# A change to a kernel

A Trainium2 kernel in raw Bass. Each change is traced through the code before it is run; then its result is given, and at the end why.

## The inputs

From the reference program:

~~~python
D_MODEL = 1024
BATCH = 1
SEQ = 512
DEPTH = 2
GRID_W = 64
CTX_LEN = 256
N_MIXERS = 2
CHUNK_A = 128
D_A = 2 * D_MODEL
GROUPS_A = 8
RET_HEADS = 4
RET_DK = D_MODEL // RET_HEADS
RET_DV = 2 * RET_DK
RET_CHUNK = 128
QK_W = RET_HEADS * RET_DK
V_W = RET_HEADS * RET_DV
B_IN_W = 2 * QK_W + 3 * V_W
ROPE_BASE = 10000.0
D_FF = 4 * D_MODEL
LN_EPS = 1e-5
DN_ALPHA = (2 * DEPTH) ** 0.25
DN_BETA = (8 * DEPTH) ** -0.25
N_A_LAYERS = (DEPTH + 1) // 2
N_B_LAYERS = DEPTH // 2
kernel_name = 'hybrid_gmlp_retention_deepnorm_dit'
_drawn_inputs = setup_inputs
def setup_inputs(seed: int = 0) -> dict:
    key = jax.random.key(seed)
    ks = jax.random.split(key, 26)
    f32 = jnp.float32
    def nrm(k, shape, scale=1.0):
        return jax.random.normal(k, shape, f32) * scale
    h_idx = jnp.arange(RET_HEADS, dtype=f32)
    decay_base = -(5.0 + h_idx) * jnp.log(2.0)
    return {
        'x': nrm(ks[0], (BATCH, SEQ, D_MODEL)),
        'c': nrm(ks[1], (BATCH, D_MODEL)),
        'ctx': nrm(ks[2], (BATCH, CTX_LEN, D_MODEL)),
        'c_ctx': nrm(ks[3], (D_MODEL,)),
        'ada_w': nrm(ks[4], (DEPTH, D_MODEL, 6 * D_MODEL), D_MODEL ** -0.5),
        'ada_b': nrm(ks[5], (DEPTH, 6 * D_MODEL), 0.02),
        'ln1_g': 1.0 + nrm(ks[6], (DEPTH, D_MODEL), 0.02),
        'ln1_b': nrm(ks[7], (DEPTH, D_MODEL), 0.02),
        'ln2_g': 1.0 + nrm(ks[8], (DEPTH, D_MODEL), 0.02),
        'ln2_b': nrm(ks[9], (DEPTH, D_MODEL), 0.02),
        'ffn_w1': nrm(ks[10], (DEPTH, D_MODEL, D_FF), D_MODEL ** -0.5),
        'ffn_w2': nrm(ks[11], (DEPTH, D_FF, D_MODEL), D_FF ** -0.5 * DN_BETA),
        'a_w_in': nrm(ks[12], (N_A_LAYERS, D_MODEL, 2 * D_A), D_MODEL ** -0.5),
        'a_b_in': nrm(ks[13], (N_A_LAYERS, 2 * D_A), 0.02),
        'a_ln_g': 1.0 + nrm(ks[14], (N_A_LAYERS, D_A), 0.02),
        'a_ln_b': nrm(ks[15], (N_A_LAYERS, D_A), 0.02),
        'a_w_s': nrm(ks[16], (N_A_LAYERS, GROUPS_A, CHUNK_A, CHUNK_A), CHUNK_A ** -0.5),
        'a_b_s': 1.0 + nrm(ks[17], (N_A_LAYERS, GROUPS_A, CHUNK_A), 0.02),
        'a_w_out': nrm(ks[18], (N_A_LAYERS, D_A, D_MODEL), D_A ** -0.5 * DN_BETA),
        'b_w_in': nrm(ks[19], (N_B_LAYERS, D_MODEL, B_IN_W), D_MODEL ** -0.5),
        'b_decay': jnp.broadcast_to(decay_base, (N_B_LAYERS, 2, RET_HEADS)) + nrm(ks[20], (N_B_LAYERS, 2, RET_HEADS), 0.05),
        'b_w_out': nrm(ks[21], (N_B_LAYERS, V_W, D_MODEL), V_W ** -0.5 * DN_BETA),
    }
def setup_inputs(seed=0):
    import zlib
    import numpy as np
    out = dict(_drawn_inputs(seed))
    spreads = {}
    factors = {'a_b_in': 8.0, 'a_ln_g': 8.0, 'a_ln_b': 8.0, 'a_b_s': 8.0}
    for name, (base, spread) in spreads.items():
        noise = np.random.default_rng([zlib.crc32(name.encode()), seed]).standard_normal(out[name].shape)
        drawn = base * np.exp(spread * noise) if base else spread * noise
        out[name] = jnp.asarray(drawn.astype(out[name].dtype))
    for name, factor in factors.items():
        out[name] = (out[name] * factor).astype(out[name].dtype)
    return out
~~~

## The kernel

This version passes the check below. Parts that the changes do not touch are left out, as marked.

~~~python
import math
from contextlib import ExitStack
import concourse.bass as bass
from concourse import mybir
F32 = mybir.dt.float32
F32R = mybir.dt.float32r
ACT = mybir.ActivationFunctionType
ALU = mybir.AluOpType
P = 128
D = 1024
KC = D // P
LAT, CTX = 4, 2
# ... lines 13 to 20 left out
CH = 4
PIECES_A = 2048 // 512
PIECES_F = 4096 // 512
UNIT = 1024
RAW, SPL = 4, 2
# ... lines 26 to 59 left out
def _mod(group, units, rows=None):
    return [(f"rows{group}", rows, "A") if n == KC - 1 else (f"mod{group}.{n}", None, None) for n in units]
# ... lines 62 to 83 left out
for _x in range(len(CHUNKS)):
    _V0 += _mod(_x, range(KC), 6) + [(f"cols{_x}", 7, "D")]
    if _x in (2, 4, 5):
        _V0 += [(f"unit{[2, 4, 5].index(_x)}", None, None)]
# ... lines 88 to 108 left out
PHASES = [
    ("v0", 1, _V0, dict(units=4, stage=2 * KC, full=2 * KC)),
    ("v", 2, _V, dict(units=4)),
    ("vz", 1, _VZ, dict(units=4)),
    ("rowsum", 1, [("rs0", 4, "A"), ("rs1", 5, "A")], {}),
    ("gmlpa", 1, _GMLP + _DOWN0, dict(units=8, stage=2 * CH, full=2 * CH, add=2 * TILES0)),
    ("gmlp", PIECES_A - 2, _GMLP + _DOWN0M,
     dict(units=8, stage=2 * CH, full=2 * CH, add=2 * TILES0)),
    ("gmlpz", 1, _GMLP + _blocks(LN_ORDER["ln0a"], 4, HALF1["gmlpz"], TILES0 - 1, "ln0a"),
     dict(units=8, stage=2 * CH, full=2 * CH, add=2 * TILES0)),
    ("ln0a", 1, _ln("ln0a"), dict(stage=2 * KC)),
    ("ffn0a", 1, [(x[0], 5, "A") if x[0] == "up1.0" else x for x in _UPS] + _DOWN0, dict(units=8, stage=2 * CH, full=2 * CH, add=2 * TILES0)),
    ("ffn0", PIECES_F - 2, _UPS + _DOWN0M, dict(units=8, stage=2 * CH, full=2 * CH, add=2 * TILES0,
                                                         mods=1)),
    ("ffn0z", 1, _UPS + _blocks(LN_ORDER["ln0b"], 4, HALF1["ffn0z"], TILES0 - 1, "ln0b"),
     dict(units=8, stage=2 * CH, full=2 * CH, add=2 * TILES0, mods=1)),
    ("ln0b", 1, _ln("ln0b"), dict(stage=2 * KC)),
    ("heads", HEADS - 1, _HEAD + _down(LAT, 16), dict(units=20, stage=18, full=16, add=2 * LAT)),
    ("headz", 1, _HEAD + _blocks(LN_ORDER["ln1a"], 16, HALF1["headz"], 1, "ln1a"),
     dict(units=20, stage=18, full=16, add=2 * LAT)),
    ("ln1a", 1, _ln("ln1a"), dict(stage=2 * KC)),
    ("ffn1a", 1, _FFN1 + _down(LAT, 4), dict(units=8, stage=CH, full=CH, add=2 * LAT)),
    ("ffn1", PIECES_F - 2, _STRASSEN, dict(units=8, splits=CH + NPROD, stage=NPROD)),
    ("ffn1z", 1, _FFN1 + [(f"down{h}.{t}", t + LAT * h, "D") for t in range(LAT) for h in range(2)]
     + [(f"down2.{LAT - 1}", 4, "D")],
     dict(units=8, stage=CH, full=CH)),
# ... lines 135 to 141 left out
PER = {}
for _n, _t, _s, _k in PHASES:
    PER[_n] = dict(step=len(_s), A=sum(s[2] == "A" for s in _s), D=sum(s[2] == "D" for s in _s), units=0, mods=0,
                   stage=0, full=0, add=0)
    PER[_n].update(_k)
    PER[_n].setdefault("splits", PER[_n]["units"])
BASE = {}
_sum = dict.fromkeys(PER["v"], 0)
for _n in ORDER:
    BASE[_n] = dict(_sum)
# ... lines 152 to 154 left out
def count(kind, phase, i, j):
    return i * PER[phase][kind] + (BASE[phase][kind] + j + 1)
def before(kind, phase, i=0):
    return i * PER[phase][kind] + BASE[phase][kind]
def step_of(phase, i, label):
    return count("step", phase, i, [s[0] for s in STEPS[phase]].index(label))
# ... lines 161 to 163 left out
def drained(phase, i, label):
    steps = STEPS[phase]
    at = [s[0] for s in steps].index(label)
    who = steps[at][2]
    mine = [s[0] for s in steps if s[2] == who]
    for order in OTHER_ORDER.get(phase, ()):
        if label in order:
            first = min(mine.index(x) for x in order)
            return who, count(who, phase, i, first + order.index(label))
    return who, count(who, phase, i, mine.index(label))
def implied(phase, label):
    if phase.startswith("ffn0") and label in ("up0.0", "up0.1") or phase == "ffn1" and label in ("up2.0", "up3.0"):
        return False
    return phase.startswith("ffn") and label.startswith("up") or phase in ("heads", "headz") and label in ("q0", "q1", "k0", "k1")
def occupants(phase, i, label):
    steps = STEPS[phase]
    at = [s[0] for s in steps].index(label)
# ... lines 181 to 185 left out
    if not (isinstance(i, int) and i == 0) and not implied(phase, label):
        same = [s for s in steps if s[1] == bank][-1]
        who, value = drained(phase, i, same[0])
        found.append((who, value - PER[phase][who]))
        if isinstance(i, int):
            return found
    for p in reversed(ORDER[:ORDER.index(phase)]):
# ... lines 193 to 197 left out
def build(nc, w_units, mod0_units, mod1_units, xT_d, x_d, ctx_d, cols_d, cvec_d, wsT_d, bs_d, bv_d, ln_d, decay_d, dist_d, rope_d,
          small_d, out_d):
    keep = ExitStack()
    with keep:
        def sem(name):
            return keep.enter_context(nc.semaphore(name))
        def sb(name, shape, dt=F32, scope=keep):
            return scope.enter_context(nc.sbuf_tensor(name, shape, dt))
        hT_hi = sb("hT_hi", [P, KC, TOK0], F32R)
        hT_lo = sb("hT_lo", [P, KC, TOK0], F32R)
        raw = sb("raw", [P, RAW, UNIT])
# ... lines 209 to 289 left out
        scr = sb("scr", [P, TILES0, TOKL], scope=in_heads)
        gs = sb("gs", [P, LAT, DV], scope=in_heads)
        y = sb("y", [P, LAT, DV], scope=in_heads)
        dec = sb("dec", [P, 2, 768], scope=in_heads)
        rope = sb("rope", [P, 2, TOKL], scope=in_heads)
        in_heads.close()
        lnbc1 = sb("lnbc1", [P, 2, D], scope=layer1)
        in_v1 = [sb(f"in_v1_{x}", [P, UNIT], F32R, layer1) for x in ("hi", "lo")]
        ln_st1 = sb("ln_st1", [P, 6, 2 * P], scope=layer1)
        sb("pad2", [P, 512], scope=layer1)
        xw1_hi = sb("xw1_hi", [P, 3, UNIT], F32R, layer1)
        xw1_lo = sb("xw1_lo", [P, 3, UNIT], F32R, layer1)
        in_scr = [sb(f"in_scr_{x}", [P, UNIT], F32R, layer1) for x in ("hi", "lo")]
        acc = sb("acc", [P, 5, 2, 512], scope=layer1)
        sraw = sb("sraw", [P, 4, 512], scope=layer1)
        layer1.close()
        at_sums = ExitStack()
        sb("pad5", [P, 2 * PW + 2 * D + 2 * UNIT], scope=at_sums)
        wsum = sb("wsum", [P, 4, UNIT], scope=at_sums)
        at_sums.close()
        bank = [keep.enter_context(nc.psum_tensor(f"bank{b}", [P, 512], F32)) for b in range(8)]
        w_in = [sem(f"w_in{s}") for s in range(RAW)]
        unit0_in = sem("unit0_in")
        unit0_hi = sem("unit0_hi")
        unit0_lo = sem("unit0_lo")
        h0_full = sem("h0_full")
# ... lines 316 to 323 stand in the diff
        combined = sem("combined")
        fold_mul = sem("fold_mul")
        folded = [sem(f"folded{t}") for t in range(LAT)]
        const_in = sem("const_in")
        cvec_in = sem("cvec_in")
        rope_in = sem("rope_in")
        xT_in = [sem(f"xT_in{x}") for x in range(len(CHUNKS))]
        mode_in = [[sem(f"mode_in{x}_{g}") for g in range(len(MOD_LOADS[x]))] for x in range(EIGHTHS)]
        modq_in = [sem(f"modq_in{s}") for s in range(2 * SLOTS_M0)]
        sel_ready = sem("sel_ready")
        res_in = sem("res_in")
        bv_in = sem("bv_in")
        lnbc_in = sem("lnbc_in")
        dec_in = sem("dec_in")
        out_done = sem("out_done")
        hi_done = sem("hi_done")
        lo_done = sem("lo_done")
        pe_step = sem("pe_step")
        act_drain = sem("act_drain")
        dve_drain = sem("dve_drain")
        stage_full = sem("stage_full")
        stage_hi = sem("stage_hi")
        stage_lo = sem("stage_lo")
        sc_zero = sem("sc_zero")
        sc_ready = sem("sc_ready")
        col_ready = sem("col_ready")
# ... lines 350 to 392 left out
        def unit_in(phase, i, k):
            u = BASE[phase]["units"] + k
            value = 16 * (u // RAW + 1) + i * (16 * PER[phase]["units"] // RAW)
            if u % RAW == 1:
                value -= 16 * (i if phase == "ffn1" else PIECES_F - 2 if phase == "ffn1z" else 0)
            return u % RAW, value
        xw0 = [(xw0_hi[:, n, :], xw0_lo[:, n, :]) for n in range(3)]
        xw1 = [(xw1_hi[:, n, :], xw1_lo[:, n, :]) for n in range(3)]
        XW = {"gmlpz": {5 + n: xw0[n] for n in range(3)}, "ffn0z": {5 + n: xw0[n] for n in range(3)},
              "headz": {17 + n: xw1[n] for n in range(3)},
              "ffn1z": {0: [x[:, :] for x in in_scr], 1: (w_hi[:, 1, :], w_lo[:, 1, :]), 2: (w_hi[:, 0, :], w_lo[:, 0, :]),
                        3: [x[:, :] for x in in_v1], 4: [x[:, :] for x in in_scr], 5: xw1[0], 6: xw1[1], 7: xw1[2]},
              "ffn0a": {1: [x[:, :] for x in in_macc], 2: [x[:, :] for x in in_mod1]},
              "heads": {1: [x[:, :] for x in in_mod1], 2: [x[:, :] for x in in_macc]},
              "ffn1a": {1: [x[:, :] for x in in_v1], 2: [x[:, :] for x in in_scr], 3: xw1[1]}}
        LAST = ("gmlpz", "ffn0z", "headz", "ffn1z")
        EARLY_UNITS = (2, 3), (4,), (5,), (6, 7)
        GATED = (4,), (5,), (6, 7), ()
        def halves_of(phase, k, i=0):
            if phase == "ffn1":
                return block_slots[(3, 0, 1, 2)[k % 4]]
            if isinstance(i, int) and i == 0 and k in XW.get(phase, ()):
                return XW[phase][k]
            s = (BASE[phase]["units"] + k + sum(ORDER.index(z) < ORDER.index(phase) for z in LAST)) % SPL
            return w_hi[:, s, :], w_lo[:, s, :]
        block_slots = [(w_hi[:, 1, :], w_lo[:, 1, :]), (w_hi[:, 0, :], w_lo[:, 0, :]), [x[:, :] for x in in_v1],
                       [x[:, :] for x in in_scr]]
        BLOCK_END = [f"up{c}.0" for c in range(CH)] + [f"q{q}.1" for q, _, _ in PRODUCTS]
        B11, B12, B22, B21 = range(4)
        T3, T1, T2, T4 = range(4)
        S3, S1, S2, S4 = range(4)
# ... lines 424 to 431 stand in the diff
        a12, a22 = gy[:, :, 0:256], gy[:, :, 256:512]
        s_of = [two(sraw[:, x, :]) for x in range(4)]
        OPERANDS = [a11, s_of[S3], a12, a22, s_of[S1], s_of[S2], s_of[S4]]
        def operand_halves(n):
            if n < 4:
                return two(pa_hi[:, n * 512:(n + 1) * 512]), two(pa_lo[:, n * 512:(n + 1) * 512])
            at = slice(2 * (n - 4), 2 * (n - 4) + 2)
            return hT_hi[:, at, TOKL:TOK0], hT_lo[:, at, TOKL:TOK0]
        def block_used(p, n):
            if n >= CH:
                return step_of("ffn1", p, BLOCK_END[n - 4])
            if p:
                return step_of("ffn1", p - 1, ("q5.1", "q6.1", "q3.1", "q4.1")[n])
            return step_of("ffn1a", 0, UNIT_END["ffn1a"][(2, 6, 7, 1)[n]])
        def ln_stage(phase, m, w):
            if m < 2:
                return stage[:, m, 0:w]
            if phase == "ln1a":
                return ln_st1[:, m - 2, 0:w]
            return ln_st0[:, m - 2, 0:w]
        def mod_done(phase, i, g, n):
            return step_of(phase, i, f"rows{g}" if n == KC - 1 else f"mod{g}.{n}")
        BASE_RES = {"start": 0, "ln0a": TILES0, "ln0b": 2 * TILES0, "ln1a": 2 * TILES0 + LAT,
                    "ln1b": 2 * TILES0 + 2 * LAT}
        BASE_STAT = {"v": 0, "ln0a": TILES0, "ln0b": 2 * TILES0, "heads": 3 * TILES0,
                     "ln1a": 3 * TILES0 + 8 * HEADS, "ln1b": 3 * TILES0 + 8 * HEADS + LAT}
# ... lines 458 to 499 left out
        def _(sp):
            def weights(u, i=0, per=0):
                if u >= RAW:
                    sp.wait_ge(lo_done, i * per + (u - RAW + 1))
                sp.dma_start(raw[:, u % RAW, :], w_units[i * per + u]).then_inc(w_in[u % RAW], 16)
# ... lines 505 to 542 left out
            sp.dma_start(raw[:, 0, 0:512], w_units[0, :, 0:512]).then_inc(unit0_in, 16)
            load_xT(0)
            for x in range(1, EIGHTHS):
                load_eighth(sp, x, 0)
                load_eighth(sp, x, 1)
                if x == 1:
                    sp.dma_start(raw[:, 0, 512:UNIT], w_units[0, :, 512:UNIT]).then_inc(w_in[0], 16)
# ... lines 550 to 573 left out
            at = BASE["gmlpa"]["units"]
# ... lines 575 to 591 left out
            at = BASE["ffn0a"]["units"]
# ... lines 593 to 602 left out
            def piece(p, units):
                for k in range(8):
                    weights(at + k, p, 8)
                    for n in units.get(k, ()):
# ... lines 607 to 615 left out
            with nc.sync.Fori(0, PIECES_F - 2) as i:
                piece(i, {1: (0, 1), 2: (2, 3), 3: (4, 5), 4: (6, 7)})
            sp.wait_ge(res_base, BASE_RES["ln0a"] + TILES0)
            load_lnbc(lnbc0, 2)
            piece(PIECES_F - 2, {0: (0, 1, 2), 1: (3, 4), 2: (5, 6), 3: (7,)})
            sp.wait_ge(dve_drain, drained("ffn0z", 0, "cols0")[1])
            sp.dma_start(rope[:, :, :], rope_d).then_inc(rope_in, 16)
            store_gate(2, 1, 2, 1)
            store_gate(3, 1, 5, 1)
            sp.wait_ge(rows_out, 96)
            sp.wait_ge(dve_drain, drained("ffn0z", 0, f"down1.{LAT - 1}")[1])
            load_gate(2, 1)
            def weights_from(first, n):
                with nc.sync.Fori(0, n // RAW) as i:
                    for k in range(RAW):
                        weights(first + k, i, RAW)
                for k in range(n // RAW * RAW, n):
                    weights(first + k)
            at = BASE["ffn1a"]["units"] + 2
            weights_from(BASE["heads"]["units"] + RAW, at - BASE["heads"]["units"] - RAW)
            weights(at)
            weights(at + 1)
            sp.wait_ge(pe_step, step_of("headz", 0, "ob0"))
            load_lnbc(lnbc1, 4)
            sp.wait_ge(dve_drain, drained("headz", 0, "down1.0")[1])
            load_gate(3, 1)
            for u in range(at + 2, at + 10):
# ... lines 643 to 655 stand in the diff
                    sp.wait_ge(res_base, BASE_RES["ln1a"] + LAT)
                    load_lnbc(lnbc1, 6)
                for x in range(4):
                    sp.wait_ge(lo_done, split + x + 1)
                    load(at + 9 if x == B12 else at + CH + UNIT_OF[x], x)
# ... lines 661 to 672 stand in the diff
                sp.wait_ge(lo_done, before("splits", "ffn1z") + k + 1)
                load(BASE["ffn1z"]["units"] + CH + k, k)
            def store(t, c):
                sp.dma_start(out_d[t * P:(t + 1) * P, c], res_lat[:, t, c]).then_inc(out_done, 16)
            for t in range(2):
                sp.wait_ge(out_ready, t + 1)
                store(t, slice(0, D))
            for h in range(2):
                sp.wait_ge(out_ready, 3 + h)
                store(2, slice(h * 512, (h + 1) * 512))
            for n, at in enumerate(LAST_PARTS[LAT - 1][:2]):
                sp.wait_ge(out_last, n + 1)
                store(LAT - 1, at)
            sp.wait_ge(out_done, 16 * (LAT + 3))
        @block.tensor
        def _(pe):
            def free(phase, i, label):
                for who, value in occupants(phase, i, label):
                    pe.wait_ge(DRAIN[who], value)
            def mm3(out, s_hi, s_lo, m_hi, m_lo, first, last):
                nc.tensor.matmul(out, s_hi, m_hi, start=first, stop=False)
                nc.tensor.matmul(out, s_hi, m_lo, start=False, stop=False)
                return nc.tensor.matmul(out, s_lo, m_hi, start=False, stop=last)
            def feature_unit(phase, i, k, groups, fresh=None):
                pe.wait_ge(lo_done, before("splits", phase, i) + (k + 1))
                hi, lo = halves_of(phase, k, i)
                for label, a, b in groups:
                    free(phase, i, label)
                    out = bank[dict((x[0], x[1]) for x in STEPS[phase])[label]][:, 0:b - a]
                    for kc in range(KC):
                        if fresh:
                            pe.wait_ge(stage_lo, before("stage", fresh[0]) + (KC if b > fresh[1] else 0) + kc + 1)
# ... lines 705 to 708 left out
            def token_units(phase, i, k0, name, tiles, between=()):
                between = dict(between)
                for q in range(4):
                    k = k0 + q
                    pe.wait_ge(lo_done, before("splits", phase, i) + (k + 1))
# ... lines 714 to 729 left out
            def down(phase, i, k0, tiles, a_hi, a_lo, ready, late=None, rows=None, columns=None):
                for half in range(2):
                    for q in range(2):
                        k = k0 + 2 * half + q
                        pe.wait_ge(lo_done, before("splits", phase, i) + (k + 1))
# ... lines 735 to 779 left out
            def down_blocks(phase, k0, order, a_hi, a_lo, ready, ln_phase=None, late=None, rows=None, columns=None):
                banks = dict((x[0], x[1]) for x in STEPS[phase])
                seen = set()
                def part(t, half, q):
                    k = k0 + 2 * half + q
                    if k not in seen:
                        seen.add(k)
                        pe.wait_ge(lo_done, before("splits", phase) + (k + 1))
# ... lines 788 to 826 left out
            def mods(x, units=range(KC)):
                if 0 in units:
                    free("v0", 0, f"rows{x}")
                for n in units:
# ... lines 831 to 880 left out
            def high_first(phase, ln_phase, first, other, rest=()):
                banks = dict((x[0], x[1]) for x in STEPS[phase])
                def part(k, group, g, pair, low):
# ... lines 884 to 886 left out
                    if pair == 0 and not low:
                        pe.wait_ge(lo_done, before("splits", phase) + k + 1)
                        free(phase, 0, label)
                    pe.wait_ge(stage_lo if low else stage_hi, before("stage", ln_phase) + KC * g + 2 * pair + 2)
# ... lines 891 to 905 left out
                part(1, other, 0, 0, False)
                part(1, other, 0, 1, False)
# ... lines 908 to 910 left out
                part(1, other, 0, 2, False)
                part(1, other, 0, 0, True)
                ln(ln_phase, 1, range(4, KC))
                part(1, other, 0, 1, True)
                part(1, other, 0, 3, False)
                part(0, first, 0, 3, True).then_inc(pe_step, 1)
                part(1, other, 0, 2, True)
# ... lines 918 to 922 left out
                part(1, other, 0, 3, True).then_inc(pe_step, 1)
# ... lines 924 to 934 left out
            def opening(kc, tiles, kinds):
# ... lines 936 to 938 left out
                for t in tiles:
                    tt = slice(t * P, (t + 1) * P)
                    for kind in kinds:
                        if t == 0 and kind < 2:
# ... lines 943 to 946 left out
                            else:
                                pe.wait_ge((hi_done, lo_done)[kind], k + 1)
# ... lines 949 to 1017 left out
            def ffn0(phase, p, first=False):
# ... lines 1019 to 1023 left out
                def rows():
                    pe.wait_ge(mod_used, PIECES_F * KC if phase == "ffn0z" else p * KC + KC)
# ... lines 1026 to 1039 left out
            with nc.tensor.Fori(0, PIECES_F - 2) as p:
# ... lines 1041 to 1106 left out
            def first_units():
# ... lines 1108 to 1120 left out
                def both(g, pair, low):
                    pe.wait_ge(stage_lo if low else stage_hi, before("stage", "ln1a") + KC * g + 2 * pair + 2)
                    for k in range(2):
                        part(g, k, pair, low)
                for k in range(2):
                    pe.wait_ge(lo_done, before("units", "ffn1a") + (k + 1))
# ... lines 1127 to 1136 left out
                for k in range(2):
                    for pair in range(KC // 2):
                        pe.wait_ge(stage_lo, before("stage", "ln1a") + KC + 2 * pair + 2)
                        last = part(1, k, pair, True)
                    last.then_inc(pe_step, 1)
            def last_blocks(ready):
                banks = dict((x[0], x[1]) for x in STEPS["ffn1z"])
                seen = set()
                def part(t, n, cs):
                    at = LAST_PARTS[t][n]
                    for c in cs:
                        k = CH + 2 * (at.start // 512) + c // 2
                        if k not in seen:
                            seen.add(k)
                            pe.wait_ge(lo_done, before("splits", "ffn1z") + (k + 1))
# ... lines 1152 to 1170 left out
            def ffn1(phase, p, first=False):
# ... lines 1172 to 1182 left out
            def strassen(p):
                for c in range(CH):
                    feature_unit("ffn1", p, c, [(f"up{c}.0", 0, TOKL)])
                for n, (q, b, opens) in enumerate(PRODUCTS):
                    pe.wait_ge(lo_done, before("splits", "ffn1", p) + CH + n + 1)
                    pe.wait_ge(stage_lo, count("stage", "ffn1", p, n))
                    hi, lo = halves_of("ffn1", CH + n, p)
                    a_hi, a_lo = operand_halves(n)
                    for t in range(2):
                        free("ffn1", p, f"q{q}.{t}")
# ... lines 1193 to 1202 left out
            ffn1("ffn1a", 0, True)
            for p in range(PIECES_F - 2):
                strassen(p)
            ffn1("ffn1z", 0)
        @block.scalar
        def _(act):
            def split_hi(phase, i, k, used):
                if isinstance(i, int) and count("units", phase, i, k) > TOTAL["units"]:
                    return
                s, value = unit_in(phase, i, k)
                if phase == "ffn1z" and k >= CH:
                    act.wait_ge(gated, k - CH + 1)
                else:
                    act.wait_ge(w_in[s], value)
                if used is not None:
                    act.wait_ge(pe_step, used)
                nc.scalar.activation(halves_of(phase, k, i)[0], raw[:, s, :], ACT.Copy).then_inc(hi_done, 1)
            def stage_split(phase, i, j, out, width):
                q = BASE[phase]["stage"] + j
                src = stage[:, q % 2, 0:width]
                if len(out.shape) == 3:
                    src = src.rearrange("p (a b) -> p a b", a=out.shape[1])
                nc.scalar.activation(out, src, ACT.Copy).then_inc(stage_hi, 1)
            def used_unit(phase, i, k):
                return step_of(phase, i, UNIT_END[phase][k])
            def block_hi(p, n):
                if p == PIECES_F - 2:
# ... lines 1230 to 1236 stand in the diff
                    act.wait_ge(w_in[s], value)
                    src = raw[:, s, :]
                act.wait_ge(pe_step, block_used(p, n))
                nc.scalar.activation(halves_of("ffn1", n, p)[0], src, ACT.Copy).then_inc(hi_done, 1)
            def operand_hi(p, n):
                if n in (0, 2, 3):
                    act.wait_ge(dve_drain, drained("ffn1", p, "up1.0" if n == 0 else "up3.0")[1])
                else:
                    act.wait_ge(s_sum, 4 * p + {1: S3, 4: S1, 5: S2, 6: S4}[n] + 1)
                nc.scalar.activation(operand_halves(n)[0], OPERANDS[n], ACT.Copy).then_inc(stage_hi, 1)
            def strassen(p):
                def relu(c):
                    act.wait_ge(pe_step, step_of("ffn1", p, f"up{c}.0"))
                    if c > 1:
                        act.wait_ge(dve_drain, drained("ffn1", p, f"up{c - 2}.0")[1])
                    nc.scalar.activation(rbuf[:, c % 2, :], bank[(6, 7, 2, 3)[c]][:, :], ACT.Relu).then_inc(relu_done, 1)
                block_hi(p, 2)
                block_hi(p, 3)
                relu(0)
                block_hi(p, 4)
                relu(1)
                block_hi(p, 5)
                operand_hi(p, 0)
                operand_hi(p, 1)
                relu(2)
# ... lines 1262 to 1281 left out
            def ln(phase):
# ... lines 1283 to 1291 left out
                for g, (t0, t1) in enumerate(LN_GROUPS[phase]):
                    v, w = (0 if t0 < LAT else 1), (t1 - t0) * P
                    for kc in range(0, KC, 2):
# ... lines 1295 to 1299 left out
                        act.wait_ge(stage_lo, BASE[phase]["stage"])
# ... lines 1301 to 1311 left out
                act.wait_ge(stage_lo, BASE[phase]["stage"] + 2 * KC)
# ... lines 1313 to 1330 left out
            for x, (a, b) in enumerate(CHUNKS):
                mod_rows("v0", 0, x, rbuf[:, 0, 0:2 * P * (b - a)], 6, step_of("v0", 0, f"cols{x - 1}") if x else None)
                if x == 0:
                    act.wait_ge(unit0_in, 16)
                    nc.scalar.activation(w_hi[:, 0, 0:512], raw[:, 0, 0:512], ACT.Copy).then_inc(unit0_hi, 1)
                if x == 1:
                    act.wait_ge(w_in[0], 16)
                    nc.scalar.activation(w_hi[:, 0, 512:UNIT], raw[:, 0, 512:UNIT], ACT.Copy).then_inc(hi_done, 1)
# ... lines 1339 to 1353 left out
            for n, (phase, i) in enumerate(V_PIECES):
                split_hi(phase, i, 1, before("step", phase, i))
# ... lines 1356 to 1373 left out
            for p in range(PIECES_A):
                phase, i = A_PIECES[p]
                begin = before("step", phase, i)
                for c in range(CH):
                    split_hi(phase, i, c + 1, begin if c == 0 else used_unit(phase, i, c - 1))
                    for g in range(2):
                        j = 2 * c + g
                        q = before("stage", phase, i) + j
                        act.wait_ge(pe_step, step_of(phase, i, f"u{c}.{g}"))
                        act.wait_ge(stage_full, before("full", phase, i) + j - 1)
# ... lines 1384 to 1403 left out
            def ffn(phase, i, groups, width, a_hi):
                begin = before("step", phase, i)
                for c in range(CH):
# ... lines 1407 to 1412 left out
                    elif phase == "ffn1z":
                        for k in EARLY_UNITS[c]:
                            split_hi(phase, i, k, used_unit(phase, i, 0) if k == CH else
                                     block_used(PIECES_F - 2, k) if k < CH else None)
# ... lines 1417 to 1421 left out
                    for g in range(groups):
                        j = groups * c + g
                        q = BASE[phase]["stage"] + j
                        act.wait_ge(pe_step, step_of(phase, i, f"up{c}.{g}"))
                        act.wait_ge(stage_full, before("full", phase, i) + (j - 1))
# ... lines 1427 to 1434 left out
                if phase == "ffn0z":
                    split_hi("heads", 0, 0, used_unit(phase, i, CH - 1))
                    act.wait_ge(mod_used, PIECES_F * KC)
# ... lines 1438 to 1449 left out
            with nc.scalar.Fori(0, PIECES_F - 2) as p:
# ... lines 1451 to 1454 left out
            def head(phase, i, h, first=False):
# ... lines 1456 to 1462 left out
                act.wait_ge(stage_full, before("full", phase, i))
# ... lines 1464 to 1532 left out
            scale_lnbc(2, lnbc1)
            ln("ln1a")
            ffn("ffn1a", 0, 1, TOKL, act_hi1)
            for p in range(PIECES_F - 2):
                strassen(p)
            ffn("ffn1z", 0, 1, TOKL, act_hi1)
            def to_psum(b, row, c, label):
                act.wait_ge(dve_drain, drained("ffn1z", 0, label)[1])
                nc.scalar.activation(bank[b][:, 0:c.stop - c.start], lnbc1[:, row, c], ACT.Copy).then_inc(row_in_psum, 1)
# ... lines 1542 to 1558 left out
        def _(dve):
# ... lines 1560 to 1564 left out
            def split_lo(phase, i, k):
                if isinstance(i, int) and count("units", phase, i, k) > TOTAL["units"]:
                    return
                dve.wait_ge(hi_done, count("splits", phase, i, k))
                s, _ = unit_in(phase, i, k)
                hi, lo = halves_of(phase, k, i)
                tt(lo, raw[:, s, :], f32(hi), ALU.subtract).then_inc(lo_done, 1)
            def stage_lo_part(phase, i, j, out, hi, width):
                q = BASE[phase]["stage"] + j
# ... lines 1574 to 1578 left out
            def stage_slot(phase, i, j, width):
                q = BASE[phase]["stage"] + j
# ... lines 1581 to 1620 left out
            def ln_pair(phase, g, kc, between=None):
# ... lines 1622 to 1625 left out
                q = BASE[phase]["stage"] + j
# ... lines 1627 to 1630 left out
                dve.wait_ge(stage_lo, q - 2 if m >= 2 else BASE[phase]["stage"])
# ... lines 1632 to 1651 left out
            def drain(phase, i, half, t, tiles):
                e = BASE[phase]["add"] + half * tiles + t
                dve.wait_ge(pe_step, step_of(phase, i, f"down{half}.{t}"))
                if not (isinstance(i, int) and e + i * PER[phase]["add"] < 2):
                    dve.wait_ge(res_added, count("add", phase, i, half * tiles + t) - 2)
                tt(gy[:, e % 2, :], bank[t][:, :], gate_of(t)[:, half * 512:(half + 1) * 512], ALU.mult)\
                    .then_inc(dve_drain, 1)
            def block_lo(p, n):
                if p == PIECES_F - 2:
                    split_lo("ffn1z", 0, n)
                    return
                dve.wait_ge(hi_done, count("splits", "ffn1", p, n))
                src = wsum[:, BLOCK_SUM[n], :] if n in BLOCK_SUM else raw[:, BLOCK_RAW[n] if n >= CH else n, :]
                hi, lo = halves_of("ffn1", n, p)
                tt(lo, src, f32(hi), ALU.subtract).then_inc(lo_done, 1)
            def down(phase, i, k0, tiles, then=None):
                if phase not in ("heads", "ffn1a"):
                    split_lo(phase, i, k0 + 1)
                split_lo(phase, i, k0 + 2)
                if then:
                    then()
                for t in range(tiles):
                    drain(phase, i, 0, t, tiles)
                split_lo(phase, i, k0 + 3)
                if phase == "ffn1a":
                    block_lo(0, 0)
                else:
                    split_lo(phase, i, k0 + 4)
                for t in range(tiles):
                    drain(phase, i, 1, t, tiles)
            C11, C12, C21, Z57, SUM16 = range(5)
            INTO = {1: (SUM16, ALU.add, 6, 1), 7: (Z57, ALU.subtract, 5, 1), 2: (C11, ALU.add, 2, 1), 4: (C21, ALU.add, 4, 1),
                    5: (Z57, ALU.add, 7, 0), 6: (SUM16, ALU.add, 1, 0), 3: (C12, ALU.add, 3, 1)}
            def strassen(p):
                def square(c):
                    dve.wait_ge(pe_step, step_of("ffn1", p, f"up{c}.0"))
                    if p == 0 and c == 2:
                        dve.wait_ge(res_added, before("add", "ffn1"))
# ... lines 1690 to 1695 stand in the diff
                        dve.wait_ge(s_sum, 4 * p + x)
                    a, b, op = ((a11, a21, ALU.subtract), (a21, a22, ALU.subtract), (s_of[S1], a11, ALU.subtract),
                                (a12, s_of[S2], ALU.add))[x]
                    tt(s_of[x], a, b, op).then_inc(s_sum, 1)
                def operand_lo(n):
                    dve.wait_ge(stage_hi, count("stage", "ffn1", p, n))
                    hi, lo = operand_halves(n)
                    tt(lo, OPERANDS[n], f32(hi), ALU.subtract).then_inc(stage_lo, 1)
                def accumulate(q):
                    a, op, last, back = INTO[q]
                    b = dict((x[0], x[1]) for x in PRODUCTS)[q]
                    for t in range(2):
                        dve.wait_ge(pe_step, step_of("ffn1", p, f"q{q}.{t}"))
                        if p >= back:
                            dve.wait_ge(dve_drain, drained("ffn1", p - back, f"q{last}.{t}")[1])
                        else:
                            dve.wait_ge(acc_zero, 1)
                        tt(acc[:, a, t, :], acc[:, a, t, :], bank[b + t][:, :], op).then_inc(dve_drain, 1)
                block_lo(p, 2)
# ... lines 1715 to 1726 stand in the diff
                operand_lo(2)
                operand_sum(S2)
                operand_lo(3)
                block_lo(p, 7)
                operand_sum(S4)
                accumulate(1)
                operand_lo(4)
                block_lo(p, 8)
                accumulate(7)
                operand_lo(5)
                block_lo(p, 9)
                accumulate(2)
                operand_lo(6)
                block_lo(p, 10)
                accumulate(4)
                accumulate(5)
                block_lo(p + 1, 0)
                accumulate(6)
                block_lo(p + 1, 1)
                accumulate(3)
            def whole(a):
                return acc[:, a, :, :]
            def combine(parts):
                for a, op in parts:
                    dve.wait_ge(dve_drain, drained("ffn1", PIECES_F - 3, "q3.1")[1])
                    tt(whole(a), whole(a), whole(SUM16), op).then_inc(combined, 1)
            def gate_sum(a, half, done):
                dve.wait_ge(dve_drain, drained("ffn1", PIECES_F - 3, "q3.1")[1])
# ... lines 1755 to 1758 left out
            def drain_block(phase, j, order):
                t, half = order[j // 2], j % 2
                e = BASE[phase]["add"] + j
# ... lines 1762 to 1766 left out
            def first_half(phase, n, order):
                dve.wait_ge(res_added, before("add", phase) + 2 * n + 1)
                nc.vector.bn_stats(out=bst[:, order[n], 0, :], in_=res(order[n])[:, 0:512])
            def second_half(phase, n, ln_phase):
                t = LN_ORDER[ln_phase][n]
                dve.wait_ge(res_added, before("add", phase) + 2 * n + 2)
# ... lines 1773 to 1801 left out
            def final_blocks(phase):
                dve.wait_ge(lnbc_in, 128)
                g = lnbc1[:, 0, :]
# ... lines 1805 to 1854 left out
            def h0(x):
# ... lines 1856 to 1861 left out
                for j in js:
# ... lines 1863 to 1869 left out
                    if j == 1:
                        dve.wait_ge(unit0_hi, 1)
                        tt(w_lo[:, 0, 0:512], raw[:, 0, 0:512], f32(w_hi[:, 0, 0:512]), ALU.subtract).then_inc(unit0_lo, 1)
                    if x == 1 and j == js[1]:
                        dve.wait_ge(hi_done, 1)
                        tt(w_lo[:, 0, 512:UNIT], raw[:, 0, 512:UNIT], f32(w_hi[:, 0, 512:UNIT]), ALU.subtract)\
                            .then_inc(lo_done, 1)
# ... lines 1877 to 1956 left out
            dve.wait_ge(dve_drain, before("D", "rowsum"))
# ... lines 1958 to 1967 left out
            dve.wait_ge(act_drain, before("A", "gmlpa"))
            dve.wait_ge(const_in, N_CONST + 32)
            for p in range(PIECES_A):
# ... lines 1971 to 1974 left out
                for c in range(CH):
# ... lines 1976 to 1986 left out
                    for h in range(2):
                        j = 2 * c + h
                        q = before("stage", phase, i) + j
# ... lines 1990 to 2015 left out
            def mod_products(phase, i, n, vectors):
                first = PIECES_F * KC - 2 * KC if phase == "ffn0z" else i * KC
# ... lines 2018 to 2041 left out
            def gate_unit(k):
                slot, value = unit_in("ffn1z", 0, k)
                dve.wait_ge(w_in[slot], value)
                half = (k - CH) // 2
                w = raw[:, slot, :].rearrange("p (a b) -> p a b", a=2)
                tt(w, w, gate_lat[:, half * 512:(half + 1) * 512].unsqueeze(1).to_broadcast([P, 2, 512]), ALU.mult)\
                    .then_inc(gated, 1)
            def ffn(phase, i, groups, width, a_hi, a_lo, tiles, vectors=0):
                share = [0, 5, 10, 14, 16] if phase == "ffn0z" else [0, 2, 4, 6, 8]
                for c in range(CH):
# ... lines 2052 to 2071 left out
                    for g in range(groups):
                        j = groups * c + g
                        q = BASE[phase]["stage"] + j
# ... lines 2075 to 2090 left out
            dve.wait_ge(act_drain, before("A", "ffn0a"))
# ... lines 2092 to 2095 left out
            with nc.vector.Fori(PIECES_MIXED, PIECES_F - 2) as p:
                ffn("ffn0", p, 2, HALF0, act_hi0, act_lo0, TILES0, 1)
            dve.wait_ge(dve_drain, before("D", "ffn0z"))
# ... lines 2099 to 2102 left out
            dve.wait_ge(act_drain, before("A", "heads"))
# ... lines 2104 to 2107 left out
            def head(phase, i, h, first=False):
# ... lines 2109 to 2150 left out
                def decayed(way, j0, full0, keys, splits):
                    for n, (kt, a, m, w) in enumerate(keys):
# ... lines 2153 to 2158 left out
                        if n in splits:
                            split_lo(phase, i, splits[n])
# ... lines 2161 to 2215 left out
            dve.wait_ge(act_drain, before("A", "ffn1a"))
            dve.wait_ge(gate_in, 96)
            ffn("ffn1a", 0, 1, TOKL, act_hi1, act_lo1, LAT)
            for p in range(PIECES_F - 2):
# ... lines 2220 to 2227 left out
        def _(pool):
# ... lines 2229 to 2235 left out
            def add_one(phase, i, half, t, tiles):
                j = half * tiles + t
                e = BASE[phase]["add"] + j
                pool.wait_ge(dve_drain, drained(phase, i, f"down{half}.{t}")[1])
                if e >= 2 * tiles or not isinstance(i, int):
                    pool.wait_ge(res_added, count("add", phase, i, j) - 2 * tiles)
# ... lines 2242 to 2247 left out
            def add_blocks(phase, ln_phase, adds):
                order = LN_ORDER[ln_phase]
                def add_block(j):
                    t, half = order[j // 2], j % 2
                    e = BASE[phase]["add"] + j
                    pool.wait_ge(dve_drain, drained(phase, 0, f"down{half}.{t}")[1])
                    pool.wait_ge(res_added, before("add", phase))
# ... lines 2255 to 2263 left out
            def ln(phase, k, lnbc, tiles):
                pool.wait_ge(lnbc_scaled, k + 1)
                pool.wait_ge(stage_lo, before("stage", phase) + 2 * KC)
# ... lines 2267 to 2273 left out
            def ln_scale(phase, k, lnbc, tiles):
                pool.wait_ge(lnbc_scaled, k + 1)
                pool.wait_ge(stage_lo, before("stage", phase) + 2 * KC)
# ... lines 2277 to 2280 left out
            def ln_shift(added, lnbc, tiles):
                pool.wait_ge(res_added, added)
                for t in range(tiles):
                    for h in range(2):
                        c = slice(h * 512, (h + 1) * 512)
                        last = gt(res(t)[:, c], res(t)[:, c], lnbc[:, 1, c], ALU.add)
                    last.then_inc(res_base, 1)
# ... lines 2288 to 2308 left out
            pool.wait_ge(res_mul, 2 * (BASE_RES["ln0b"] - TILES0))
            add("ffn0a", 0, TILES0)
            with nc.gpsimd.Fori(0, PIECES_MIXED) as p:
                add("ffn0", p, TILES0)
            for half in range(2):
                p = PIECES_MIXED + half
                for h in range(2):
                    for t in range(TILES0):
                        add_one("ffn0", p, h, t, TILES0)
                    shift_some(count("add", "ffn0", p, h * TILES0 + TILES0 - 1), half, range(3 * h, 3 * h + 3))
            for p in range(PIECES_MIXED + 2, PIECES_F - 2):
                add("ffn0", p, TILES0)
            add_blocks("ffn0z", "ln0b", 2 * TILES0)
            ln("ln0b", 1, lnbc0, LAT)
            pool.wait_ge(res_base, BASE_RES["ln1a"])
            def head_powers(h):
                for t in range(LAT):
                    power("heads", h, t, t)
                for n, t in enumerate(reversed(range(LAT))):
                    power("heads", h, LAT + n, 4 + t)
            with nc.gpsimd.Fori(0, HEADS - 1) as h:
                head_powers(h)
                add("heads", h, LAT)
            head_powers(HEADS - 1)
            pool.wait_ge(y_step, 8 * HEADS)
            add_blocks("headz", "ln1a", 2 * LAT)
# ... lines 2335 to 2355 stand in the diff
                part = acc[:, 0:2, t, :] if t < 2 else acc[:, 2:4, t - 2, :]
                nc.gpsimd.dma_start(res(t).rearrange("p (a b) -> p a b", a=2), part, accum_op=ALU.add).then_inc(folded[t], 16)
            def last_shift(t, c, done, out=0):
                pool.wait_ge(scaled, done)
                last = gt(res(t)[:, c], res(t)[:, c], lnbc1[:, 1, c], ALU.add)
                if out:
                    last.then_inc(out_ready, 1)
            h0, h1 = slice(0, 512), slice(512, D)
            power("ln1b", 0, 0, 0)
            last_shift(0, h0, 1)
            power("ln1b", 0, 1, 1)
            pool.wait_ge(end_step, 2)
            last_shift(0, h1, 1, 1)
            last_shift(1, h0, 2)
            last_shift(1, h1, 2, 1)
            power("ln1b", 0, 2, 2)
            last_shift(2, h0, 3, 1)
            last_shift(2, h1, 4, 1)
            power("ln1b", 0, 3, 3)
            last_shift(3, slice(768, D), 5, 1)
def kernel(**inputs):
    import numpy as _np
    import concourse.bacc as _bacc
    from concourse import mybir as _mybir
    from concourse.bass_utils import run_bass_kernel_spmd as _run
    a = {k: _np.asarray(v) for k, v in inputs.items()}
# ... lines 2382 to 2387 left out
    def ffn_units(w1, w2):
        for p in range(PIECES_F):
            yield feature_units(w1[:, p * 512:(p + 1) * 512])
            yield token_units(w2[p * 512:(p + 1) * 512])
    def units():
        w_in, w_out = a["a_w_in"][0], a["a_w_out"][0]
        yield token_units(w_in[:, 2048:])
        for p in range(PIECES_A):
            yield feature_units(w_in[:, p * 512:(p + 1) * 512])
            yield token_units(w_out[p * 512:(p + 1) * 512])
        yield from ffn_units(a["ffn_w1"][0], a["ffn_w2"][0])
        w_in, w_out = a["b_w_in"][0], a["b_w_out"][0]
        for h in range(HEADS):
            yield feature_units(w_in[:, h * DK:(h + 1) * DK])
            yield feature_units(w_in[:, 1024 + h * DK:1024 + (h + 1) * DK])
            for part in range(3):
                at = 2048 * (part + 1) + h * DV
                yield token_units(w_in[:, at:at + DV])
# ... lines 2406 to 2417 left out
    arrays = {
        "w_units": _np.concatenate(list(units())),
# ... lines 2420 to 2447 left out
~~~

## The check

Each version is built for the chip and then run in the instruction-level simulator with its race detector on. The run must end, and the outputs must be finite and agree with the reference within bounds. A version can fail by a data race, a semaphore race, a deadlock, NaN or inf, wrong values, a read of memory that it has not written, or a refusal by the build. The simulator fills memory that was never written with NaN and refuses most reads of bytes that still belong to an earlier tile.

## Change 1, to the kernel above

~~~diff
--- before.py
+++ after.py
@@ -316,8 +316,8 @@
         h0_hi = sem("h0_hi")
         mod0_in = [sem(f"mod0_in{s}") for s in range(SLOTS_M0)]
         mod1_in = [sem(f"mod1_in{s}") for s in range(SLOTS_M1)]
-        t_base = [sem(f"t_base{x}") for x in range(4)]
-        t_sum = [sem(f"t_sum{x}") for x in range(4)]
+        t_base = sem("t_base")
+        t_sum = sem("t_sum")
         s_sum = sem("s_sum")
         relu_done = sem("relu_done")
         acc_zero = sem("acc_zero")
@@ -424,8 +424,7 @@
         BLOCK_RAW = {CH: B11, CH + 2: B21, CH + 6: B22}
         BLOCK_SUM = {CH + 1: T3, CH + 3: T4, CH + 4: T1, CH + 5: T2}
         UNIT_OF = (0, 2, 3, 1)
-        T_BASE = {T3: B12, T1: B11, T2: B22, T4: B21}
-        T_SPLIT = {T3: CH + 1, T4: CH + 3, T1: CH + 4, T2: CH + 5}
+        T_ORDER = (T1, T3, T2, T4)
         def two(ap):
             return ap.rearrange("p (a b) -> p a b", a=2)
         a11, a21 = stage[:, :, 0:256], stage[:, :, 256:512]
@@ -643,13 +642,12 @@
                 weights(u)
             def load(u, slot):
                 sp.dma_start(raw[:, slot, :], w_units[u]).then_inc(w_in[slot], 16)
-            def load_base(p, x):
+            def load_base(p):
                 if p:
-                    sp.wait_ge(lo_done, before("splits", "ffn1", p - 1) + T_SPLIT[x] + 1)
-                sp.dma_start(wsum[:, x, :], w_units[BASE["ffn1"]["units"] + 8 * p + CH + UNIT_OF[T_BASE[x]]]).then_inc(t_base[x], 16)
+                    sp.wait_ge(lo_done, before("splits", "ffn1", p - 1) + CH + 2)
+                sp.dma_start(wsum[:, T3, :], w_units[BASE["ffn1"]["units"] + 8 * p + CH + UNIT_OF[B12]]).then_inc(t_base, 16)
             sp.wait_ge(pe_step, step_of("ffn1a", 0, "up3.0"))
-            for x in (T3, T1, T2, T4):
-                load_base(0, x)
+            load_base(0)
             for p in range(PIECES_F - 2):
                 at, split = BASE["ffn1"]["units"] + 8 * p, before("splits", "ffn1", p)
                 if p == 2:
@@ -661,12 +659,9 @@
                 sp.wait_ge(lo_done, split + CH + 1)
                 load(at + 8, B11)
                 if p < PIECES_F - 3:
-                    load_base(p + 1, T3)
+                    load_base(p + 1)
                 sp.wait_ge(lo_done, split + CH + 3)
                 load(at + 11, B21)
-                if p < PIECES_F - 3:
-                    for x in (T4, T1, T2):
-                        load_base(p + 1, x)
                 sp.wait_ge(lo_done, split + CH + NPROD)
                 load(at + 10, B22)
             for k in range(CH):
@@ -1230,7 +1225,7 @@
                     split_hi("ffn1z", 0, n, block_used(p, n))
                     return
                 if n in BLOCK_SUM:
-                    act.wait_ge(t_sum[BLOCK_SUM[n]], 16 * (p + 1))
+                    act.wait_ge(t_sum, 4 * p + T_ORDER.index(BLOCK_SUM[n]) + 1)
                     src = wsum[:, BLOCK_SUM[n], :]
                 else:
                     s, value = unit_in("ffn1", p, CH + BLOCK_RAW[n] if n >= CH else n)
@@ -1690,6 +1685,15 @@
                     dve.wait_ge(relu_done, CH * p + c + 1)
                     tt((stage, gy)[c // 2][:, c % 2, :], bank[(6, 7, 2, 3)[c]][:, :], rbuf[:, c % 2, :], ALU.mult)\
                         .then_inc(dve_drain, 1)
+                def weight_sum(x):
+                    if x == T1:
+                        dve.wait_ge(t_base, 16 * (p + 1))
+                    s, value = unit_in("ffn1", p, CH + {T1: B11, T3: B22, T2: B22, T4: B21}[x])
+                    dve.wait_ge(w_in[s], value)
+                    if x in (T2, T4):
+                        dve.wait_ge(t_sum, 4 * p + T_ORDER.index(x))
+                    other = wsum[:, {T1: T3, T3: T3, T2: T1, T4: T2}[x], :]
+                    tt(wsum[:, x, :], other, raw[:, s, :], ALU.add).then_inc(t_sum, 1)
                 def operand_sum(x):
                     dve.wait_ge(dve_drain, drained("ffn1", p, "up1.0" if x == S3 else "up3.0")[1])
                     if x in (S2, S4):
@@ -1715,12 +1719,16 @@
                 block_lo(p, 3)
                 square(0)
                 block_lo(p, 4)
+                weight_sum(T1)
+                weight_sum(T3)
                 square(1)
                 operand_sum(S3)
                 operand_lo(0)
                 block_lo(p, 5)
                 operand_lo(1)
+                weight_sum(T2)
                 square(2)
+                weight_sum(T4)
                 block_lo(p, 6)
                 square(3)
                 operand_sum(S1)
@@ -2335,21 +2343,8 @@
             ln_scale("ln1a", 2, lnbc1, LAT)
             pool.wait_ge(res_mul, 2 * (BASE_RES["ln1b"] - TILES0))
             add("ffn1a", 0, LAT)
-            def weight_sum(p, x):
-                pool.wait_ge(t_base[x], 16 * (p + 1))
-                if x == T2:
-                    pool.wait_ge(t_sum[T1], 16 * (p + 1))
-                if x == T4:
-                    pool.wait_ge(t_sum[T2], 16 * (p + 1))
-                at = BASE["ffn1"]["units"] + 8 * p + CH
-                other = (w_units[at + UNIT_OF[B22]], w_units[at + UNIT_OF[B12]], wsum[:, T1, :], wsum[:, T2, :])[x]
-                nc.gpsimd.dma_start(wsum[:, x, :], other, accum_op=ALU.add).then_inc(t_sum[x], 16)
             nc.gpsimd.memset(acc[:, :, :, :], 0.0).then_inc(acc_zero, 1)
-            for p in range(PIECES_F - 2):
-                for x in (T3, T1, T2, T4):
-                    weight_sum(p, x)
-                if p == 0:
-                    ln_shift(before("add", "ffn1"), lnbc1, LAT)
+            ln_shift(before("add", "ffn1"), lnbc1, LAT)
             pool.wait_ge(res_base, BASE_RES["ln1b"])
             for t in range(LAT):
                 pool.wait_ge(fold_mul, 2 if t < 2 else 4)
~~~

### Trace

1. Hunks in order.
 - Semaphores: the lists `t_base[4]` and `t_sum[4]` become one `t_base` and one `t_sum`.
 - Tables: `T_BASE` and `T_SPLIT` go; `T_ORDER = (T1, T3, T2, T4)` comes.
 - SP: `load_base(p)` now loads only B12 into `wsum[:, T3, :]`, and the later `load_base` calls for T4, T1, T2 go.
 - ACT: `block_hi` waits `t_sum` at `4 * p + T_ORDER.index(...) + 1`.
 - DVE: a new `weight_sum(x)` writes `wsum[:, x, :]` from a `wsum` row plus a `raw` slot; four calls enter `strassen`.
 - Pool: its `weight_sum` with accumulating DMAs goes; `memset` and `ln_shift` stay.

2. Sums. Before, `other` was (B22, B12, T1, T2) on bases (B12, B11, B22, B21) for (T3, T1, T2, T4): T3=B12+B22, T1=B11+B12, T2=B22+T1, T4=B21+T2. After, `wsum[:, T3, :]` holds B12, so T1=B12+B11, T3=B12+B22 in place, T2=T1+B22, T4=T2+B21. The values agree, and T1 takes B12 before T3 overwrites it.

3. Is `other` ready each time? T1 waits `t_base` at `16 * (p + 1)`: 16, 32, ..., 96 for p=0..5, one load per piece. T2 waits `t_sum` at 4p+2 (T1 and T3 done), T4 at 4p+3. The read-after-write on one engine, which the Trainium skill says needs a semaphore, is therefore covered. T3 in place after T1's read is a read followed by a later write on DVE, with no `t_sum` wait between the two.

4. ACT counts. `BLOCK_SUM` maps block 5 to T3, 7 to T4, 8 to T1, 9 to T2. For p=0 the waits are 2, 4, 1, 3; for p=5, 22, 24, 21, 23. DVE alone increments `t_sum`, in order T1, T3, T2, T4, so each count names its producer.

5. Which slots are read? B11, B12, B22, B21 = 0, 1, 2, 3. The load loop puts `at + CH + UNIT_OF[x]` in slots 0, 2, 3: units at+4, at+7, at+5. Slot 1 gets at+9, and B12 (at+6) goes to `wsum`. `weight_sum` reads slot 0 (T1), slot 2 (T3, T2) and slot 3 (T4), never slot 1, so the special `u % RAW == 1` value does not arise. Slots 0, 2, 3 get two loads a piece, 32 on `w_in`, matching `i * (16 * 8 // 4)`.

6. Could the engines wait in a circle? DVE at T1 needs `t_base` and `w_in[0]`; T3 needs slot 2, loaded after `lo_done >= split + 3`; T4 needs slot 3, loaded after `split + 4`. Blocks 2 and 3 precede all of these on DVE. ACT reaches block 5 after `relu(1)`, and T3 precedes `square(1)` without needing it. `load_base(p + 1)` waits for split+6, the low half of block 5 in p, which needs only T3 of p. No cycle appears.

7. Is `wsum` reused too early? `load_base(p+1)` waits for block 5's low half; the DVE operations reading that row (T1, T3, the low half) are all before it, and ACT's read precedes it through `hi_done`. T1 of p+1 overwrites row T1 after block 8 of p, whose low half waited for `hi_done`. Rows T2 and T4 follow alike. For p=0, T1's `t_base` wait carries SP's `pe_step` wait on `up3.0`, the gate previously guarding the loads. That closes this region as far as the printed lines go.

8. When is each `raw` slot reloaded? SP's printed sequence after the load loop is:
 - `sp.wait_ge(lo_done, split + CH + 1)`, then `load(at + 8, B11)`, slot 0;
 - `sp.wait_ge(lo_done, split + CH + 3)`, then `load(at + 11, B21)`, slot 3;
 - `sp.wait_ge(lo_done, split + CH + NPROD)`, then `load(at + 10, B22)`, slot 2.
 None waits on `t_sum`, so each is safe only if the sum's read comes before the awaited `lo_done` increment.

9. Slot 2: split+11 is block 10. T3 and T2 stand long before `block_lo(p, 10)` on DVE. Slot 3: split+7 is block 6. The new order is `square(2)`, `weight_sum(T4)`, `block_lo(p, 6)`; T4's read comes before that increment. Both are ordered.

10. Slot 0: split+5 is block 4, because blocks 0 to 3 count split+1 to split+4. The new DVE order is `block_lo(p, 4)`, then `weight_sum(T1)`, `weight_sum(T3)`. For p=0, `block_lo(0, 4)` computes from `raw[:, 0, :]` and raises `lo_done` to split+5. SP is released there and issues the DMA of unit at+8 into `raw[:, 0, :]`. T1 then still has to read `raw[:, 0, :]`, 1024 fp32 columns on 128 partitions, and may first stand at its `t_base` wait. Does anything else hold the DMA? The `load` function has only the `dma_start` and its increment. The preceding SP waits ask for split+1 to split+4 and, in some pieces, `res_base`; none asks for T1. The removed Pool code read B11 from DRAM, so earlier no sum depended on this slot.

11. Does T1's `w_in[0]` wait help? It asks for B11's own value, reached before block 4's split, so it orders T1 after the old load and does nothing against the new one. Queue order on DVE does not reach the DMA either. The pair, DVE read and DMA write of slot 0, is unordered at p=0, at p=3, and at p=5, where at+8 is the first unit of `ffn1z`.

12. Weighing. Operands are fp32 SBUF tensors on VectorE, legal; no new tensor is added, and the semaphore count falls. Wrong T1 values could also follow if the DMA lands early, but the unordered pair exists on every schedule and the race detector meets it in the first piece. The forecast is a data race on `raw` slot 0 between `weight_sum(T1)` and the load of unit at+8.

Verdict before the run: it fails with a data race (chance of passing: 4 in 100).

### Result

The version failed with a data race.

~~~text
RaceCondition: Single-core race (core 0)
WRITE(raw) without proper synchronization with prior op READ(raw) which is DVE instruction #1491, but this WRITE is only synchronized with DVE instructions through #1490. The current op is SDMA packets on HWDGE queue of SP (qSPDynamicHW) engines 0,1,2,3,4,5,6,7,8,9,10,11,12,13,14,15 (#362 on engine 0).
Prior Instruction I-15071 : DVE TensorTensor wait:S[w_in0]>=832 out=[dt.float32@wsum_set+1024:[[4096, 128], [1, 1024]]] in=[dt.float32@wsum_set:[[4096, 128], [1, 1024]], dt.float32@raw_set:[[4096, 128], [1, 1024]]] op=AluOpType.add  update:S[t_sum]++1
Current Instruction I-596 :  SP DMACopy wait:S[lo_done]>=205 out=[dt.float32@raw_set:[[4096, 128], [1, 1024]]] in=[dt.float32@w_units_d_set+27262976:[[1024, 128], [1, 1024]]] queue=qSPDynamicHW mode=Copy oob_is_err=True cce_op=AluOpType.bypass single_packet=False ant_dge_precooked=True  update:S[w_in0]+=16
~~~

## Trying a fix

Step 10 found this fault. I-15071 is `weight_sum(T1)` reading slot 0 behind `w_in0` 832; I-596 is `load(at + 8, B11)`, released by `lo_done` 205, which is split+5 at p=0. DVE #1490 precedes that read, #1491. SP must also wait for T1's own `t_sum` increment.

~~~diff
--- before.py
+++ after.py
@@ -658,4 +658,5 @@
                     load(at + 9 if x == B12 else at + CH + UNIT_OF[x], x)
                 sp.wait_ge(lo_done, split + CH + 1)
+                sp.wait_ge(t_sum, 4 * p + 1)
                 load(at + 8, B11)
                 if p < PIECES_F - 3:
~~~

T1 is the first of four `t_sum` increments a piece, so `4 * p + 1` completes its slot 0 read before the DMA. T1 needs only B11 and `load_base(p)`, both issued earlier by SP, so no circle forms. Slots 2 and 3 are already ordered by blocks 10 and 6. The uncounted increments follow T1 on DVE. The remaining risk is a second fault in left-out lines, such as other users of the `wsum` space. Chance of passing: 88 in 100.

The patched version passed the check.

The passing run confirms that the check finds no race once SP also waits for `t_sum` at `4 * p + 1`; the patched version was not run on a chip. The patch cures the fault and gives up only the early start of that load beside T1's read. "SP must also wait" is too strong: `weight_sum(T1)` placed before `block_lo(p, 4)` would put the read before the awaited `lo_done` increment; that order was not run.

## Why change 1 failed

The deciding rule is the race detector's: a DMA write into a slot must be ordered after each read of it, and a count raised by an earlier instruction of the reader's queue does not cover the read. Before the change no sum read slot 0, so block 4's low half was enough. The Trainium skill calls unsynchronised access to the same memory a real hazard, so a chip could give T1 wrong weights if the new unit lands during or before the read, for instance while T1 stands at `t_base`; not run.

The trace in hindsight. The forecast before the first run was right, and step 10 decided it.

Step 10 is false in "The removed Pool code read B11 from DRAM": `T_BASE` gave T1 the base B11, loaded by SP, and Pool's `other` for T1 was `w_units[at + UNIT_OF[B12]]`. Its conclusion stands, since no sum read slot 0. Its "in some pieces" is one piece, because the `res_base` wait stands under `if p == 2:`.

Step 6 is false in "needs only T3 of p": `block_hi` also waits for `pe_step` at `block_used(p, n)`.

The counts in steps 4, 5 and 9 recount correctly. The patched version keeps the orders of steps 3, 6, 7 and 9, which settles those doubts for the check only.

To carry over. When a change adds a read of a staged SBUF slot, find the waits that release the slot's next DMA load and check that one of them awaits an increment made by the new read or ordered after it. An increment made earlier on the reader's queue does not cover the read.
